# A change to a kernel

A Trainium2 kernel in Tile. Each change is traced through the code before it is run; then its result is given, and at the end why.

## The inputs

From the reference program:

~~~python
D_MODEL = 1024
BATCH = 1
SEQ = 256
DEPTH = 2
GRID_W = 64
CTX_LEN = 256
EPS = 1e-6
N_MOD = 6
SSD_HEADS = 16
SSD_HEAD_DIM = 64
SSD_INNER = SSD_HEADS * SSD_HEAD_DIM
SSD_GROUPS = 4
SSD_STATE = 128
SSD_CONV = 5
SSD_CHUNK = 128
SSD_BC = SSD_GROUPS * SSD_STATE
SSD_CONV_DIM = SSD_INNER + 2 * SSD_BC
SSD_STATE_COLS = SSD_CONV_DIM + 2 * SSD_HEADS
CF_CH = 1024
CF_KERNEL = 31
AB_IN = SSD_INNER + SSD_STATE_COLS + 2 * CF_CH
AB_OUT = SSD_INNER + CF_CH
HG_HEADS = 8
HG_DK = 128
HG_DV = D_MODEL // HG_HEADS
HG_KEY = HG_HEADS * HG_DK
HG_VAL = HG_HEADS * HG_DV
HG_CHUNK = 64
HG_IN = HG_KEY + 2 * HG_VAL + 2 * HG_KEY
N_EXPERTS = 16
N_EXPERT_GROUPS = 4
EXPERTS_PER_GROUP = N_EXPERTS // N_EXPERT_GROUPS
TOP_K = 2
D_EXPERT = 512
N_EVEN = (DEPTH + 1) // 2
N_ODD = DEPTH // 2
kernel_name = "hybrid_ssd_conformer_hgrn2_moe_dit"
~~~

The reference program's inputs, by name, type and shape:

~~~text
x: float32 [1, 256, 1024]
c: float32 [1, 1024]
ctx: float32 [1, 256, 1024]
c_ctx: float32 [1024]
mod_w: float32 [2, 1024, 6144]
mod_b: float32 [2, 6144]
norm_mix_g: float32 [2, 1024]
norm_ffn_g: float32 [2, 1024]
router_w: float32 [1024, 16]
router_b: float32 [16]
moe_w_gate: float32 [2, 16, 1024, 512]
moe_w_up: float32 [2, 16, 1024, 512]
moe_w_down: float32 [2, 16, 512, 1024]
ab_w_in: float32 [1, 1024, 5152]
ssd_conv_w: float32 [1, 5, 2048]
ssd_conv_b: float32 [1, 2048]
ssd_dt_bias: float32 [1, 2, 16]
ssd_a_log: float32 [1, 2, 16]
ssd_d: float32 [1, 16]
ssd_norm_g: float32 [1, 1024]
cf_dw_w: float32 [1, 31, 1024]
cf_dw_b: float32 [1, 1024]
cf_ln_g: float32 [1, 1024]
cf_ln_b: float32 [1, 1024]
ab_w_out: float32 [1, 2048, 1024]
hg_w_in: float32 [1, 1024, 5120]
hg_lb: float32 [2, 1024]
hg_norm_g: float32 [1, 128]
hg_w_out: float32 [1, 1024, 1024]
final_norm_g: float32 [1024]
~~~

## The kernel

This version passes the check below. Parts that the changes do not touch are left out, as marked.

~~~python
from contextlib import ExitStack
import concourse.bass as bass
# ... lines 3 to 8 stand in the diff
ALU = mybir.AluOpType
AX = mybir.AxisListType
PSUM = bass.MemoryType.PSUM
DRAM = bass.MemoryType.DRAM
D = 1024
# ... lines 14 to 17 left out
def bc(ap, shape):
    return ap.to_broadcast(shape)
class Stream:
# ... lines 21 to 24 left out
        self.tiles = {}
        self.loaded = 0
        self.rings = []
    def add(self, key, *src):
        self.index[key] = len(self.plan)
        self.plan.append((key, src))
    def ring(self, pool, depth, name, last=None):
        self.rings.append({"pool": pool, "depth": depth, "name": name, "used": 0,
                           "end": len(self.plan) if last is None else self.index[last] + 1})
        self.fill()
    def fill(self):
# ... lines 36 to 52 left out
    def done(self, key):
        self.tiles.pop(key)[1]["used"] -= 1
        self.fill()
def build(tc, I, out, dbg=None, stop=None, marks=None):
    nc = tc.nc
    ctx = ExitStack()
    def mark(label):
        if marks is not None:
            marks.append((label, int(nc.get_next_instruction_name()[2:])))
    PE, DV, SC, GP, SY = nc.tensor, nc.vector, nc.scalar, nc.gpsimd, nc.sync
    dbg = dbg or {}
    def dump(name, ap):
        if name in dbg:
            GP.dma_start(dbg[name], ap)
    def mm(o, l, r, start=True, stop=True):
        PE.matmul(o, l, r, start=start, stop=stop, skip_group_check=True)
    const = ctx.enter_context(tc.tile_pool(name="const", bufs=1))
    ringp = ctx.enter_context(tc.tile_pool(name="ringp", bufs=1))
    wp = ctx.enter_context(tc.tile_pool(name="wp", bufs=2))
    dram = ctx.enter_context(tc.tile_pool(name="dram", bufs=1, space=DRAM))
    ps = ctx.enter_context(tc.tile_pool(name="ps", bufs=1, space=PSUM))
    ctx.enter_context(tc.manual_schedule())
    NPS = [4, 2]
    def ps_acc():
# ... lines 77 to 84 stand in the diff
    w_in = I["ab_w_in"][0]
    w_out = I["ab_w_out"][0]
    hw_in = I["hg_w_in"][0]
    hw_out = I["hg_w_out"][0]
    def plan_mod(l, b):
        for kh in range(2):
            S.add(("mod", l, b, kh), rows(I["mod_w"][l], 512 * kh, 4, 512 * b, 512))
# ... lines 92 to 103 left out
    for b in (0, 2, 1, 3):
        plan_mod(0, b)
    CV_AT = {1: 0, 4: 1, 6: 2}
    def plan_cvg(i):
        S.add(("cvg", i), rows(w_in, 0, 8, CV0 + 128 * i, 128), rows(w_in, 0, 8, CG0 + 128 * i, 128))
    for i in range(8):
        S.add(("xbc", i), rows(w_in, 0, 8, XBC0 + 256 * ((i + 4) % 8), 256))
# ... lines 111 to 123 stand in the diff
        for hf in range(2):
# ... lines 125 to 132 stand in the diff
                for j in (2 * hb, 2 * hb + 1):
                    S.add(("hq", j), rows(hw_in, 0, 8, 256 * j, 256))
            else:
                for kh in range(2):
                    S.add(("hb", b, kh), rows(hw_in, 512 * kh, 4, 512 * b, 512))
    for b in (2, 3):
        for kh in range(2):
            S.add(("hb", b, kh), rows(hw_in, 512 * kh, 4, 512 * b, 512))
    for hf in range(2):
# ... lines 142 to 145 left out
    tmpc = stt.enter_context(tc.tile_pool(name="tmpc", bufs=1, side="right"))
# ... lines 147 to 149 left out
    xld = []
    for t in range(4):
        x = tmpc.tile([128, D], F32, name=f"xld{t}")
        SC.dma_start(x, (I["ctx"] if t < 2 else I["x"])[0, 128 * (t % 2):128 * (t % 2) + 128, :])
        xld.append(x)
# ... lines 155 to 173 left out
    GP.iota(jp, pattern=[[1, 128]], base=0, channel_multiplier=-1)
# ... lines 175 to 195 left out
    dskip = bcast_load("dskip", I["ssd_d"][0], 16)
# ... lines 197 to 202 left out
        DV.tensor_scalar(t, jp, 0.0, None, op0=op)
        return t
    ident = mask("ident", ALU.is_equal)
    mU = mask("mU", ALU.is_ge)
    mL = mask("mL", ALU.is_le)
    mSU = mask("mSU", ALU.is_gt)
    mSL = mask("mSL", ALU.is_lt)
# ... lines 210 to 228 left out
    def par(name, i=0, n=1):
        o = where[name] + i
        return pcolf[:, o:o + n]
    modc = [const.tile([128, 48, 2], F32, name=f"modc{l}") for l in range(2)]
    def mod_block(l, b):
        acc = ps_acc()
        for kh in range(2):
            w = S.get(("mod", l, b, kh))
            for k in range(4):
                mm(acc[32 * k:32 * k + 32], sT[:, 4 * kh + k, :], w[:, k, :], kh == 0, kh == 1)
            S.done(("mod", l, b, kh))
        sb = wp.tile([128, 512], F32, name="modsb", tag="tmp", bufs=2)
        SC.activation(sb, acc, AF.Copy)
        def fin():
            p = ps_tr()
            for c in range(4):
                mm(p[:, 2 * c:2 * c + 2], sb[:, 128 * c:128 * c + 128], qsel)
            DV.tensor_tensor(modc[l][:, 4 * b:4 * b + 4, :], p[:, 0:8].rearrange("p (c i) -> p c i", i=2),
                             bc(par("mod_b", 48 * l + 4 * b, 4)[:, :, None], [128, 4, 2]), op=ALU.add)
        return fin
    A1 = [const.tile([128, 8, 2], F32, name=f"A1{l}") for l in range(2)]
    A4 = [const.tile([128, 8, 2], F32, name=f"A4{l}") for l in range(2)]
    def mod_gain(dst, l, v, gname, k0=0, n=8):
# ... lines 252 to 254 left out
        for hf in range(2):
# ... lines 256 to 260 left out
    wsrc = [ctx.enter_context(tc.tile_pool(name="wbase", bufs=1))]
    npiece = [0]
    def prep(w, scale=None, eng=None):
# ... lines 264 to 266 left out
        hi = pool.tile([128, 1024], F32R, name="wh", tag="wh", bufs=2)
        lo = pool.tile([128, 1024], F32R, name="wl", tag="wl", bufs=2)
# ... lines 269 to 279 left out
    class Pieces:
# ... lines 281 to 286 left out
        def get(self, i):
# ... lines 288 to 292 left out
            return self.got.pop(i)
    def piece(key, i, last, **kw):
        def f():
            w = S.get(key)
            if w.shape[1] == 8:
                v = w[:, :, 128 * i:128 * i + 128]
            else:
                v = w[:, 2 * i:2 * i + 2, :]
            r = prep(v, **{k: (x() if k == "eng" else x) for k, x in kw.items()})
            if last:
                S.done(key)
            return r
        f.key = key
        return f
    mark("norm")
    stack_m = ExitStack()
    mid = stack_m.enter_context(tc.tile_pool(name="mid", bufs=1))
    stack_ea = ExitStack()
# ... lines 311 to 317 stand in the diff
        SC.activation(r, r, AF.Sqrt)
        DV.reciprocal(r, r)
# ... lines 320 to 326 stand in the diff
    xT0 = []
    def transposed(src, k):
        p = ps_tr()
        for t in range(4):
            PE.transpose(p[:, 128 * t:128 * t + 128], src[t](k), ident)
        return p
    for k in range(8):
        p = transposed([lambda k, x=x: x[:, 128 * k:128 * k + 128] for x in xld], k)
        x = cc(name="xT0")
        SC.activation(x, p, AF.Copy)
        xT0.append(x)
    def to_channels(p, k, gain, shift, hi, lo, perm=False):
        tmp = wp.tile([128, 512], F32, name="tmp", tag="tmp", bufs=2)
        SC.activation(tmp[:, 0:256], p[:, 0:256], AF.Identity, scale=gain[:, k, 1:2], bias=shift[:, k, 1:2])
        if perm:
            SC.activation(tmp[:, 256:512].rearrange("p (c r) -> p r c", r=4),
                          p[:, 256:512].rearrange("p (r c) -> p r c", r=4),
                          AF.Identity, scale=gain[:, k, 0:1], bias=shift[:, k, 0:1])
        else:
            SC.activation(tmp[:, 256:512], p[:, 256:512], AF.Identity, scale=gain[:, k, 0:1], bias=shift[:, k, 0:1])
        DV.tensor_copy(hi[:, k], tmp)
        DV.tensor_tensor(lo[:, k], tmp, hi[:, k].bitcast(F32), op=ALU.subtract)
    hpool = tc.tile_pool(name="ea", bufs=1, side="right")
# ... lines 350 to 357 left out
    eap = stack_ea.enter_context(hpool)
    hh = eap.tile([128, 8, 512], F32R, name="hh")
    hl = eap.tile([128, 8, 512], F32R, name="hl")
    for hf in range(2):
# ... lines 362 to 388 left out
    def merged(a, b):
        ta, tb = sum(x[0] for x in a), sum(x[0] for x in b)
        r, i, j, ca, cb = [], 0, 0, 0.0, 0.0
        while i < len(a) or j < len(b):
# ... lines 393 to 396 left out
            else:
                cb += b[j][0]
                r.append(b[j])
                j += 1
        return r
    def cm_gemm(acc, w, hh, hl, n=512, c0=0):
        h, l = w
        for k in range(8):
            mm(acc[:, 0:n], h[:, k], hh[:, k, c0:c0 + n], k == 0, False)
            mm(acc[:, 0:n], h[:, k], hl[:, k, c0:c0 + n], False, False)
        for k in range(8):
            mm(acc[:, 0:n], l[:, k], hh[:, k, c0:c0 + n], False, k == 7)
    UL = 602
    NU = 2
    co = [None] * 8
    def rows79(t, o):
        a = t[:, o:o + 64]
        return bass.AP(tensor=a.tensor, offset=a.offset, ap=[list(a.ap[0]), [79, 4], [1, 64]])
    def cf_evac(i, av, ag):
        while bgq and bgq[0][1] <= i - NU:
            run_bg()
        u = eap.tile([128, UL], F32, name="u", tag="u", bufs=NU)
        GP.memset(u, 0.0)
        sg = eap.tile([128, 512], F32, name="sg", tag="sg", bufs=2)
        SC.activation(sg, ag, AF.Sigmoid)
        DV.tensor_tensor(u[:, 15:271], av[:, 0:256], sg[:, 0:256], op=ALU.mult)
# ... lines 423 to 440 stand in the diff
    later = []
    def run_later():
        for f in later:
            f()
        later.clear()
    def cm_parts(P, n, hh, hl, done):
        def f():
            acc = ps_acc()
            cm_gemm(acc, P.get(n), hh, hl)
# ... lines 450 to 455 stand in the diff
            PA["v"] = acc
        def ga(acc):
            cf_evac(i, PA.pop("v"), acc)
        return cm_parts(P, n, hh, hl, va) + cm_parts(P, n + 1, hh, hl, ga)
    st1 = ExitStack()
    e1 = st1.enter_context(tc.tile_pool(name="e1", bufs=1))
# ... lines 462 to 468 stand in the diff
    def conv5(i, acc):
        x = xin[i % 2]
        SC.activation(x[:, 2:258], acc[:, 0:256], AF.Copy)
        SC.activation(x[:, 260:516], acc[:, 256:512], AF.Copy)
        a = e1.tile([128, 516], F32, name="xa", tag="xa", bufs=2)
        DV.tensor_scalar(a[:, 0:514], x[:, 0:514], par("sc_w", i), par("sc_b", i), op0=ALU.mult, op1=ALU.add)
        for k in range(1, 5):
            DV.scalar_tensor_tensor(a[:, 0:514], x[:, k:k + 514], par("sc_w", 16 * k + i), a[:, 0:514],
                                    op0=ALU.mult, op1=ALU.add)
        a2 = a.rearrange("p (s c) -> p s c", s=2)[:, :, 0:256]
        if i < 8:
# ... lines 480 to 486 stand in the diff
            for q in range(4):
                SC.activation(T[q][:, g, :], a2[:, q // 2, 128 * (q % 2):128 * (q % 2) + 128], AF.Silu)
            src = [BT[q][:, g, :] for q in range(4)]
            dst = [Bk[q][:, g, :] for q in range(4)]
        def fin():
            if i >= 12:
                return
            p = ps_tr()
            for q in range(4):
                PE.transpose(p[:, 128 * q:128 * q + 128], src[q], ident)
            for q in range(4):
                SC.activation(dst[q], p[:, 128 * q:128 * q + 128], AF.Copy)
        return fin
    wdz = e1.tile([128, 8, 128], F32, name="wdz")
    GP.memset(wdz, 0.0)
    GP.tensor_copy(wdz[:, :, 0:32], wdt)
    lst = [lambda: prep(wdz)]
    for i in range(8):
        lst += [piece(("xbc", i), 0, False), piece(("xbc", i), 1, True)]
        if i in CV_AT:
            lst += [piece(("cvg", CV_AT[i]), 0, False), piece(("cvg", CV_AT[i]), 1, True)]
    P = Pieces(lst)
    dtT = e1.tile([32, 512], F32, name="dtT")
    def dt_task():
        acc = ps_acc()
# ... lines 512 to 517 left out
    for i in range(8):
# ... lines 519 to 521 left out
        if i in CV_AT:
            tasks += cvg_tasks(CV_AT[i], P, n)
            n += 2
    run_tasks(tasks, 0.6)
    p = ps_tr()
    for t in range(4):
        PE.transpose(p[:, 32 * t:32 * t + 32], dtT[:, 128 * t:128 * t + 128], ident[0:32, 0:32])
# ... lines 529 to 533 left out
    run_later()
    DV.scalar_tensor_tensor(e, xdt, -1.0, xdt, op0=ALU.mult, op1=ALU.max)
    SC.activation(e, e, AF.Exp, scale=-1.0)
    DV.tensor_scalar(mx, xdt, 0.0, None, op0=ALU.max)
    DV.tensor_scalar(zz, e, 2.0, None, op0=ALU.add)
    DV.reciprocal(zz, zz)
    DV.tensor_tensor(zz, zz, e, op=ALU.mult)
    DV.tensor_tensor(z2, zz, zz, op=ALU.mult)
    DV.tensor_scalar(rr, z2, 1.0 / 17, None, op0=ALU.mult)
# ... lines 543 to 550 stand in the diff
    for d in range(2):
        p = ps_tr()
        r = la[:, d].rearrange("p t h -> p (t h)")
# ... lines 554 to 565 stand in the diff
    stack_s = ExitStack()
    sp = stack_s.enter_context(tc.tile_pool(name="sp", bufs=1))
    def stile(name, shape, bufs=1, dt=F32):
        return sp.tile(list(shape), dt, name=name, tag=name, bufs=bufs)
    def heads(x):
        return x.rearrange("p c (b q) -> p (c b) q", q=64)
    def hb(x, d, t, h0=0, n=16):
        return bc(x[:, d, t, h0:h0 + n][:, :, None], [128, n, 64])
    def state_tasks(d, t, Sin, Sout):
        r = []
        for hf in range(2):
            xe = {}
# ... lines 578 to 585 stand in the diff
                    G = 2 * hf + g
                    mm(acc[:, 256 * g:256 * g + 256], Bk[t][:, G, :], xe[g].rearrange("p h q -> p (h q)"))
                o = Sout()[:, 512 * hf:512 * hf + 512]
                if Sin is None:
                    SC.activation(o, acc, AF.Copy)
                else:
                    o3 = o.rearrange("p (h q) -> p h q", q=64)
                    GP.tensor_tensor(o3, Sin()[:, 512 * hf:512 * hf + 512].rearrange("p (h q) -> p h q", q=64),
                                     hb(dec, d, t, 8 * hf, 8), op=ALU.mult)
                    DV.tensor_tensor(o, o, acc, op=ALU.add)
            r += [(0.0, pre), (0.9, f)]
        return r
    SS = {}
    def Sx(name):
        def f():
            if name not in SS:
                SS[name] = stile("S", [128, D], 4)
            return SS[name]
        return f
    TY, CB = {}, {}
    def cb_task(t):
        def f():
            pcb = ps_acc()
            for g in range(4):
                mm(pcb[:, 128 * g:128 * g + 128], BT[t][:, g, :], CT[t][:, g, :])
            CB[t] = []
            for d in range(2):
                c = stile(f"cb{d}", [128, 4, 128])
                DV.tensor_tensor(c, pcb.rearrange("p (g l) -> p g l", g=4),
# ... lines 615 to 708 stand in the diff
            lst += [piece(("cvg", f[1]), 0, False), piece(("cvg", f[1]), 1, True)]
    P = Pieces(lst)
    fill = []
    n = 0
    for f in FILL:
        if f[0] == "cvg":
# ... lines 715 to 721 stand in the diff
    mark("z")
    sto_ = ExitStack()
    og = sto_.enter_context(tc.tile_pool(name="og", bufs=1))
    oh = [og.tile([128, 512], F32R, name=f"oh{c}") for c in range(8)]
    ol = [og.tile([128, 512], F32R, name=f"ol{c}") for c in range(8)]
    pss = ps_y()
    P = Pieces([piece(("z", i), 0, True) for i in range(8)])
    def z_task(i):
        def f():
            acc = ps_acc()
            cm_gemm(acc, P.get(i), hh, hl)
            run_later()
# ... lines 734 to 744 stand in the diff
                later2.append(lambda: [mm(pss[:, t:t + 1], yq[:, 128 * t:128 * t + 128], ones[:, 0:1],
                                          i == 0 and t == 0, i == 7) for t in range(4)])
            later.append(fin)
        return (5.5, f)
    later2 = []
    for i in range(8):
        us, f = z_task(i)
        f()
        while len(later2) > 1:
            later2.pop(0)()
        bg(us, 1.0)
    run_later()
    while later2:
        later2.pop(0)()
    rso = const.tile([128, 4], F32, name="rso")
    DV.tensor_scalar(rso, pss[:, 0:4], 1.0 / D, EPS, op0=ALU.mult, op1=ALU.add)
# ... lines 761 to 767 left out
    xp = ctx.enter_context(tc.tile_pool(name="xp", bufs=1, side="right"))
    X = xp.tile([128, 4, D], F32, name="X")
# ... lines 770 to 772 left out
    op_ = stack_o.enter_context(tc.tile_pool(name="op", bufs=1, side="right"))
    def ch_sum(src, sq=False):
# ... lines 775 to 796 left out
        SC.activation(mus, mu, AF.Copy, scale=1.0 / D)
# ... lines 798 to 829 left out
    for part in (0, 1):
        lst = []
        for hf in range(2):
# ... lines 833 to 836 left out
        P = Pieces(lst)
        o_h, o_l = ((oh, ol), (fh, fl_))[part]
        for hf in range(2):
            accs = tm_gemm(P, 4 * hf, lambda k, t: (o_h[k][:, 128 * t:128 * t + 128], o_l[k][:, 128 * t:128 * t + 128]), 4)
            for t in range(4):
                sl = slice(512 * hf, 512 * hf + 512)
                m = m2r[1 if t < 2 else 0]
                tmp = op_.tile([128, 512], F32, name="otmp", tag="otmp", bufs=2)
# ... lines 845 to 859 left out
    GP.iota(iot, pattern=[[1, 128]], base=0, channel_multiplier=0, allow_small_or_imprecise_dtypes=True)
    tokf = const.tile([128, 4], F32, name="tokf")
    GP.iota(tokf, pattern=[[128, 4]], base=0, channel_multiplier=1, allow_small_or_imprecise_dtypes=True)
# ... lines 863 to 865 left out
        DV.scalar_tensor_tensor(tmp, Xt, r, gain, op0=ALU.mult, op1=ALU.mult)
        DV.tensor_tensor(dst, tmp, shift, op=ALU.add)
    def moe(l, X, streams):
        nt = len(streams)
        T = 128 * nt
        CAP = 96 if nt == 4 else 64
# ... lines 872 to 877 left out
        def mt(name, shape, bufs=1, dt=F32):
            return mp.tile(list(shape), dt, name=name, tag=name, bufs=bufs)
        st2 = ExitStack()
        rp = st2.enter_context(tc.tile_pool(name=f"rp{l}", bufs=1))
# ... lines 882 to 888 left out
        for t in range(nt):
            sq = rp.tile([128, D], F32, name="sq", tag="sq", bufs=2)
            ss = rp.tile([128, 1], F32, name="ss", tag="ss", bufs=2)
# ... lines 892 to 910 left out
        wsrc.append(st3.enter_context(tc.tile_pool(name=f"mw{l}", bufs=1)))
# ... lines 912 to 932 left out
        og = first_max(gs, 4, "og")
# ... lines 934 to 938 left out
        DV.tensor_tensor(f4(ms), f4(sel), og4, op=ALU.mult)
        DV.tensor_tensor(ms, ms, ogb, op=ALU.add)
# ... lines 941 to 953 left out
        DV.tensor_tensor(oo, o1, o2, op=ALU.add)
# ... lines 955 to 1006 left out
        XT = {}
        def stage_b(e):
            hi, lo = mt("xh", [128, 8, CAP], 2, F32R), mt("xl", [128, 8, CAP], 2, F32R)
# ... lines 1010 to 1019 left out
        def gemm3(acc, lhs, P, i0, k0, nk, last):
            for j in range(nk // 2):
                wh, wl = P.get(i0 + j)
                for q in range(2):
                    k = k0 + 2 * j + q
                    a, b = lhs(k)
                    mm(acc[0:CAP], a, wh[:, q], k == 0, False)
                    mm(acc[0:CAP], a, wl[:, q], False, False)
                    mm(acc[0:CAP], b, wh[:, q], False, k == last)
        lst = []
        def pieces_of(*keys):
            for key in keys:
                for i in range(2):
                    lst.append(piece(key, i, i == 1, eng=lambda n=len(lst): GP if n % 4 == 3 else DV))
# ... lines 1034 to 1038 left out
        P = Pieces(lst)
        n = 0
        AG, HT = {}, {}
        def stage_d(e):
            ag, au = AG.pop(e)
            s = mt("sg", [CAP, 512], 2)
            SC.activation(s, ag[0:CAP], AF.Silu)
            DV.tensor_tensor(s, s, au[0:CAP], op=ALU.mult)
            return s
        def stage_t(e, s):
            p = ps_tr()
            for c in range(4):
                PE.transpose(p[:, CAP * c:CAP * c + CAP], s[:, 128 * c:128 * c + 128], ident[0:CAP, 0:CAP])
            hi, lo = mt("ah", [128, 4, CAP], 2, F32R), mt("al", [128, 4, CAP], 2, F32R)
            v = p[:, 0:4 * CAP].rearrange("p (c l) -> p c l", c=4)
            SC.activation(hi, v, AF.Copy)
# ... lines 1055 to 1067 stand in the diff
        stage_b(0)
        sprev = None
        for e in range(NEXP):
            hi, lo = XT.pop(e)
            ag, au = ps_acc(), ps_acc()
            gemm3(ag, lambda k: (hi[:, k], lo[:, k]), P, n, 0, 8, 7)
# ... lines 1074 to 1076 left out
            gemm3(au, lambda k: (hi[:, k], lo[:, k]), P, n, 0, 8, 7)
# ... lines 1078 to 1090 left out
        wsrc.pop()
        mark(f"comb{l}")
        sto = ExitStack()
        ov = sto.enter_context(tc.tile_pool(name=f"ov{l}", bufs=1))
        most = nc.values_load(cnti[0:1, 0:1], min_val=0, max_val=T)
        with tc.If(most > CAP):
            rvD = dram.tile([128, nt * 3, 16], F32, name=f"rvD{l}")
            SY.dma_start(rvD[:, :, :], rv.rearrange("p t i e -> p (t i) e"))
            with tc.For_i(0, NEXP, 1) as e:
# ... lines 1100 to 1106 left out
                for b in range(1, NB):
                    DV.tensor_scalar(col[:, :, 0], col[:, :, 0], -float(CAP), None, op0=ALU.add)
                    ir, ig = slots(lambda t, i: col[:, t, i:i + 1] if isinstance(i, int) else col[:, t, i])
                    gather(xg[0], ig)
                    xT = ov.tile([128, 8, CAP], F32, name="oxT")
                    for hf in range(2):
                        p = ps_tr()
                        for c in range(4):
                            k = 4 * hf + c
                            PE.transpose(p[:, CAP * c:CAP * c + CAP], xg[0][:, 128 * k:128 * k + 128], ident[0:CAP, 0:CAP])
                        SC.activation(xT[:, 4 * hf:4 * hf + 4], p[:, 0:4 * CAP].rearrange("p (c l) -> p c l", c=4), AF.Copy)
                    gu = []
                    for w in ("moe_w_gate", "moe_w_up"):
                        acc = ps_acc()
                        for kh in range(2):
                            wt_ = weights(w, 512 * kh, 4, 0, 512)
                            for k in range(4):
                                mm(acc[0:CAP], xT[:, 4 * kh + k], wt_[:, k], kh == 0 and k == 0, kh == 1 and k == 3)
                        gu.append(acc)
                    s_ = ov.tile([CAP, 512], F32, name="os")
                    SC.activation(s_, gu[0][0:CAP], AF.Silu)
                    DV.tensor_tensor(s_, s_, gu[1][0:CAP], op=ALU.mult)
                    p = ps_tr()
                    for c in range(4):
# ... lines 1131 to 1144 stand in the diff
        m5 = {}
        for i in sorted(set(streams)):
            m5[i] = fp.tile([128, D], F32, name=f"m5{i}")
            row_bcast(m5[i], lambda c, i=i: modc[l][:, 40 + c, i:i + 1])
        for t in range(nt):
            yt = fp.tile([128, 2, D], F32, name="yt", tag="yt", bufs=nt)
# ... lines 1151 to 1154 left out
            DV.tensor_tensor(X[:, t], X[:, t], yt[:, 0], op=ALU.add)
        st.close()
    iot_desc = const.tile([128, 16], F32, name="iot_desc")
    GP.iota(iot_desc, pattern=[[-1, 16]], base=32, channel_multiplier=0, allow_small_or_imprecise_dtypes=True)
    moe(0, X, [1, 1, 0, 0])
    dump("Xmoe0", X)
    if stop == "moe0":
# ... lines 1162 to 1174 stand in the diff
    lbc = const.tile([128, 5, 8], F32, name="lbc")
    h0, h1 = par("hg_lb", 0, 8), par("hg_lb", 8, 8)
    DV.tensor_tensor(lbc[:, 0], h0, h1, op=ALU.max)
    DV.tensor_tensor(lbc[:, 1], h0, lbc[:, 0], op=ALU.subtract)
    DV.tensor_tensor(lbc[:, 2], h1, lbc[:, 0], op=ALU.subtract)
    SC.activation(lbc[:, 1:3], lbc[:, 1:3], AF.Exp)
# ... lines 1181 to 1185 left out
    DV.tensor_tensor(lbc[:, 2], lbc[:, 3], lbc[:, 1], op=ALU.subtract)
# ... lines 1187 to 1189 left out
    def ht(name, shape, bufs=1, dt=F32):
        return hp.tile(list(shape), dt, name=name, tag=name, bufs=bufs)
# ... lines 1192 to 1197 left out
    for d in range(2):
        m = ht(f"mc{d}", [128, 128])
        DV.tensor_tensor(m, (mU, mL)[d], bd, op=ALU.mult)
        mC.append(m)
        m = ht(f"me{d}", [128, 128])
        DV.tensor_tensor(m, (mSL, mSU)[d], bd, op=ALU.mult)
        mE.append(m)
    mG = []
    for d in range(2):
        m = ht(f"mg{d}", [128, 132])
        for c in range(2):
            i = 64 * c + (31, 32)[d]
            DV.tensor_copy(m[:, 128 + c:129 + c], mC[d][:, i:i + 1])
            DV.tensor_scalar(m[:, 64 * c:64 * c + 64], mC[d][:, 64 * c:64 * c + 64], mC[d][:, i:i + 1], None,
                             op0=ALU.subtract)
            DV.tensor_copy(m[:, 130 + c:131 + c], bd[:, 64 * c:64 * c + 1])
        mG.append(m)
    hw = stg.enter_context(tc.tile_pool(name="hw", bufs=1))
    def hwt(name, shape, bufs=1, dt=F32):
        return hw.tile(list(shape), dt, name=name, tag=name, bufs=bufs)
    stx = ExitStack()
    hx = stx.enter_context(tc.tile_pool(name="hx", bufs=1))
    hh = hx.tile([128, 8, 512], F32R, name="hh")
    hl = hx.tile([128, 8, 512], F32R, name="hl")
# ... lines 1222 to 1228 stand in the diff
            DV.tensor_scalar(x[i].rearrange("p h d -> p (h d)"), X[:, t, 512 * i:512 * i + 512], r, None, op0=ALU.mult)
        xn.append(lambda k, x=x: x[k // 4][:, k % 4])
    for k in range(8):
        to_channels(transposed(xn, k), k, A1[1], modc[1][:, 0:8, :], hh, hl, perm=True)
# ... lines 1233 to 1235 left out
    def blk(b):
        return [piece(("hb", b, kh), i, i == 1) for kh in range(2) for i in range(2)]
    mark("hg")
    lst = []
    for hb in range(2):
        lst += blk(4 + hb)
        lst += [piece(("hq", j), i, i == 1) for j in (2 * hb, 2 * hb + 1) for i in range(2)]
        lst += blk(6 + hb) + blk(8 + hb)
    lst += blk(2) + blk(3)
    P = Pieces(lst)
    n = 0
    o_sb = [hwt(f"osb{a}", [128, 8, 128]) for a in range(2)]
    for hb in range(2):
        lbr, lb1 = hwt("lbr", [128, 512]), hwt("lb1", [128, 512])
        for dst, i in ((lbr, 2), (lb1, 4)):
            p = ps_tr()
            for c in range(4):
                PE.transpose(p[:, 128 * c:128 * c + 128], bc(lbc[:, i, 4 * hb + c:4 * hb + c + 1], [128, 128]), ident)
# ... lines 1254 to 1268 left out
        fl = lambda x: x.rearrange("p h d -> p (h d)")
        Sd, kend, qrel, att, em = [], {}, {}, {}, {}
        for d in range(2):
# ... lines 1272 to 1302 left out
            for a in range(2):
# ... lines 1304 to 1307 left out
                SC.activation(fl(x), p, AF.Exp)
                DV.tensor_tensor(x, x, kk[d, t], op=ALU.mult)
                kend[d, t] = x
                pk = ps_tr()
                for h in range(4):
                    PE.transpose(pk[:, 128 * h:128 * h + 128], kk[d, t][:, h], ident)
# ... lines 1314 to 1316 left out
                for hf in range(2):
                    pg = ps_acc()
                    pv = pg[:, 0:264].rearrange("p (h l) -> p h l", h=2)
                    for i in range(2):
                        mm(pv[:, i], lf[d, t][:, 2 * hf + i], mG[d])
                    hs = slice(2 * hf, 2 * hf + 2)
                    SC.activation(qr[:, hs], pv[:, :, 0:128], AF.Exp)
                    SC.activation(kr[:, hs], pv[:, :, 0:128], AF.Exp, scale=-1.0)
                    SC.activation(ee[:, hs], pv[:, :, 128:132], AF.Exp)
                DV.tensor_tensor(qr, qr, q[:, :, 128 * a:128 * a + 128], op=ALU.mult)
                DV.tensor_tensor(kr, kr, pk.rearrange("p (h l) -> p h l", h=4), op=ALU.mult)
                pa = ps_acc()
                for h in range(4):
                    mm(pa[:, 128 * h:128 * h + 128], kr[:, h], qr[:, h])
                x = hwt("w2", [128, 4, 128], 22)
# ... lines 1332 to 1343 stand in the diff
                a, cc_ = divmod(c, 2)
                r0 = 64 * cc_
                sm = hwt("sm", [128, 4, 128], 2)
# ... lines 1347 to 1353 stand in the diff
                        mm(p[:, 128 * h:128 * h + 128], kend[d, 2 + a][r0:r0 + 64, h], v[2 + a][r0:r0 + 64, h])
                    for h in range(4):
                        DV.scalar_tensor_tensor(Sd[d][:, h], Sd[d][:, h], em[d, a][:, h, 2 + cc_:3 + cc_],
# ... lines 1357 to 1367 stand in the diff
        n += 4
        for a in range(2):
            g = hwt("gs", [128, 4, 128], 2)
            SC.activation(g.rearrange("p h d -> p (h d)"), accs[a], AF.Silu)
            DV.tensor_tensor(g, g, bc(hgng[:, None, :], [128, 4, 128]), op=ALU.mult)
            ov = o_sb[a][:, 4 * hf:4 * hf + 4]
            DV.tensor_tensor(ov, ov, g, op=ALU.mult)
# ... lines 1375 to 1377 left out
    hwt = lambda name, shape, bufs=1, dt=F32: tw.tile(list(shape), dt, name=name, tag=name, bufs=bufs)
    mark("out1")
    oth, otl = hwt("oth", [128, 8, 256], dt=F32R), hwt("otl", [128, 8, 256], dt=F32R)
    for k in range(8):
        p = ps_tr()
        for a in range(2):
            PE.transpose(p[:, 128 * a:128 * a + 128], o_sb[a][:, k], ident)
# ... lines 1385 to 1387 left out
        SC.activation(hv, pv, AF.Copy)
        DV.tensor_tensor(lv, pv, hv.bitcast(F32), op=ALU.subtract)
    m2 = hwt("m2", [128, D])
    row_bcast(m2, lambda c: modc[1][:, 16 + c, 0:1])
    P = Pieces([piece(("ho", hf, kh), i, i == 1) for hf in range(2) for kh in range(2) for i in range(2)])
    for hf in range(2):
        accs = tm_gemm(P, 4 * hf, lambda k, t: (oth[:, k, 128 * t:128 * t + 128], otl[:, k, 128 * t:128 * t + 128]), 2)
        for a in range(2):
            sl = slice(512 * hf, 512 * hf + 512)
            tmp = hwt("gs", [128, 512], 2)
# ... lines 1398 to 1407 left out
    with tc.tile_pool(name="fin", bufs=1) as fp:
        fg = fp.tile([128, D], F32, name="fg")
        GP.dma_start(fg, bass.AP(tensor=I["final_norm_g"].tensor, offset=I["final_norm_g"].offset,
                                 ap=[[0, 128], [1, D]]))
        for a in range(2):
            sq = fp.tile([128, D], F32, name="sq", tag="sq", bufs=2)
            ss = const.tile([128, 1], F32, name="ss", tag="ss", bufs=4)
# ... lines 1415 to 1424 left out
_OUTS = [((1, 256, 1024), "float32")]
def kernel(**inputs):
# ... lines 1427 to 1437 left out
    shape, dtype = _OUTS[0]
# ... lines 1439 to 1443 left out
~~~

## The check

Each version is built for the chip and then run in the instruction-level simulator with its race detector on. The run must end, and the outputs must be finite and agree with the reference within bounds. A version can fail by a data race, a semaphore race, a deadlock, NaN or inf, wrong values, a read of memory that it has not written, or a refusal by the build. The simulator fills memory that was never written with NaN and refuses most reads of bytes that still belong to an earlier tile. Tile gives a tile its slot at its first write; tiles of one tag take their slots in the order in which the code first writes them, while other ready work may be reordered; a deadlock over slots is found when the kernel is built.

## Change 1, to the kernel above

~~~diff
--- before.py
+++ after.py
@@ -3,6 +3,7 @@
 import concourse.tile as tile
 from concourse import mybir
 F32 = mybir.dt.float32
+BF16 = mybir.dt.bfloat16
 F32R = mybir.dt.float32r
 I32 = mybir.dt.int32
 AF = mybir.ActivationFunctionType
@@ -77,8 +78,8 @@
         return ps.tile([128, 512], F32, name="acc", tag="acc", bufs=NPS[0])
     def ps_tr():
         return ps.tile([128, 512], F32, name="tr", tag="tr", bufs=NPS[1])
-    def ps_y():
-        return ps.tile([128, 1024], F32, name="y", tag="y", bufs=1)
+    def ps_y(shape=(128, 512), dt=F32):
+        return ps.tile(list(shape), dt, name="y", tag="y", bufs=2)
     S = Stream(nc)
     def rows(ap, r0, n, c0, w):
         return ap[r0:r0 + 128 * n, c0:c0 + w].rearrange("(k p) c -> p k c", p=128)
@@ -111,13 +112,15 @@
         if i in CV_AT:
             plan_cvg(CV_AT[i])
     FILL = []
+    MODS = [("mod", 0, b) for b in range(4, 12)] + [("mod", 1, b) for b in range(12)]
     for i in range(3, 8):
-        FILL += [("cvg", i), ("mod", 2 * i - 2), ("mod", 2 * i - 1)] if i < 7 else [("cvg", i)]
+        FILL.append(("cvg", i))
+        FILL += MODS[5 * (i - 3):5 * (i - 3) + 5] if i < 7 else []
     for f in FILL:
         if f[0] == "cvg":
             plan_cvg(f[1])
         else:
-            plan_mod(0, f[1])
+            plan_mod(f[1], f[2])
     for i in range(8):
         S.add(("z", i), rows(w_in, 0, 8, Z0 + 128 * i, 128))
     for part in (0, 1):
@@ -125,8 +128,6 @@
             for kh in range(2):
                 S.add(("o", part, hf, kh), rows(w_out, 1024 * part + 512 * kh, 4, 512 * hf, 512))
     plan_moe(0)
-    for b in range(12):
-        plan_mod(1, b)
     for hb in range(2):
         for b in (4 + hb, None, 6 + hb, 8 + hb):
             if b is None:
@@ -311,7 +312,7 @@
     def cc(shape=(128, 512), dt=F32, name="cc"):
         return mid.tile(list(shape), dt, name=name, tag="cc", bufs=20)
     def tt(dt=F32, name="tt"):
-        return mid.tile([128, 8, 128], dt, name=name, tag="tt", bufs=4)
+        return mid.tile([128, 4, 128], dt, name=name, tag="tt", bufs=8)
     def rstd_of(ss, n, name):
         r = wp.tile([128, ss.shape[1]], F32, name=name, tag=name, bufs=4)
         DV.tensor_scalar(r, ss, 1.0 / n, EPS, op0=ALU.mult, op1=ALU.add)
@@ -320,7 +321,7 @@
         return r
     for t in range(4):
         ss = const.tile([128, 1], F32, name="ss", tag="ss", bufs=4)
-        SC.activation(ps_y(), xld[t], AF.Square, accum_out=ss)
+        SC.activation(ps_y([128, D], BF16), xld[t], AF.Square, accum_out=ss)
         r = rstd_of(ss, D, "rst")
         DV.tensor_scalar(xld[t], xld[t], r, None, op0=ALU.mult)
     pcols([0, 1])
@@ -423,18 +424,20 @@
         DV.tensor_tensor(rows79(u, 286), av[:, 256:512].rearrange("p (r c) -> p r c", c=64),
                          sg[:, 256:512].rearrange("p (r c) -> p r c", c=64), op=ALU.mult)
         co[i] = cc(name="co")
-        ca = eap.tile([128, 572], F32, name="ca", tag="ca", bufs=1)
+        ca = [eap.tile([128, 572], F32, name="ca", tag="ca", bufs=2) for _ in range(2)]
         def tap(k):
             def f():
                 w = par("cf_w", 8 * k + i)
                 if k == 0:
-                    DV.tensor_scalar(ca, u[:, 0:572], w, par("cf_b", i), op0=ALU.mult, op1=ALU.add)
-                elif k < 30:
-                    DV.scalar_tensor_tensor(ca, u[:, k:k + 572], w, ca, op0=ALU.mult, op1=ALU.add)
+                    DV.tensor_scalar(ca[0], u[:, 0:572], w, par("cf_b", i), op0=ALU.mult, op1=ALU.add)
+                elif k == 1:
+                    DV.tensor_scalar(ca[1], u[:, 1:573], w, None, op0=ALU.mult)
                 else:
-                    DV.scalar_tensor_tensor(co[i][:, 0:256], u[:, 30:286], w, ca[:, 0:256], op0=ALU.mult, op1=ALU.add)
-                    DV.scalar_tensor_tensor(co[i][:, 256:512].rearrange("p (r c) -> p r c", c=64),
-                                            rows79(u, 301), w, rows79(ca, 271), op0=ALU.mult, op1=ALU.add)
+                    DV.scalar_tensor_tensor(ca[k % 2], u[:, k:k + 572], w, ca[k % 2], op0=ALU.mult, op1=ALU.add)
+                if k == 30:
+                    DV.tensor_tensor(co[i][:, 0:256], ca[0][:, 0:256], ca[1][:, 0:256], op=ALU.add)
+                    DV.tensor_tensor(co[i][:, 256:512].rearrange("p (r c) -> p r c", c=64),
+                                     rows79(ca[0], 271), rows79(ca[1], 271), op=ALU.add)
             return f
         for k in range(31):
             bgq.append((len(bgq), i, tap(k)))
@@ -450,6 +453,10 @@
             run_later()
             done(acc)
         return [(5.1, f)]
+    def mod_task(l, b):
+        f = mod_block(l, b)
+        run_later()
+        later.append(f)
     PA = {}
     def cvg_tasks(i, P, n):
         def va(acc):
@@ -462,7 +469,7 @@
     xin = [e1.tile([128, 518], F32, name=f"xin{i}") for i in range(2)]
     for x in xin:
         GP.memset(x, 0.0)
-    xs = [tt(name="xs") for _ in range(4)]
+    xs = [[tt(name="xs") for _ in range(2)] for _ in range(4)]
     BT = [cc([128, 4, 128], name="BT") for _ in range(4)]
     CT = [cc([128, 4, 128], name="CT") for _ in range(4)]
     Bk = [cc([128, 4, 128], name="Bk") for _ in range(4)]
@@ -480,7 +487,7 @@
             t = eap.tile([128, 512], F32, name="xsT", tag="sg", bufs=2)
             SC.activation(t.rearrange("p (s c) -> p s c", s=2), a2, AF.Silu)
             src = [t[:, 128 * q:128 * q + 128] for q in range(4)]
-            dst = [xs[q][:, i, :] for q in range(4)]
+            dst = [xs[q][i // 4][:, i % 4, :] for q in range(4)]
         else:
             g = (i - 8) % 4
             T = BT if i < 12 else CT
@@ -543,8 +550,8 @@
     for c in (15, 13, 11, 9, 7, 5, 3):
         DV.scalar_tensor_tensor(rr, rr, 1.0 / c, z2, op0=ALU.add, op1=ALU.mult)
     DV.scalar_tensor_tensor(rr, rr, 1.0, zz, op0=ALU.add, op1=ALU.mult)
-    sm7 = mid.tile([128, 7, 2, 4, 16], F32, name="sm7")
-    dt, la, ac, nac, eac, dte_, dec = (sm7[:, i] for i in range(7))
+    sm5 = mid.tile([128, 5, 2, 4, 16], F32, name="sm5")
+    dt, la, eac, dte_, dec = (sm5[:, i] for i in range(5))
     DV.scalar_tensor_tensor(dt.rearrange("p d t h -> p (d t h)"), rr, 2.0, mx, op0=ALU.mult, op1=ALU.add)
     for d in range(2):
         DV.tensor_tensor(la[:, d], dt[:, d], bc(anegb[:, None, 16 * d:16 * d + 16], [128, 4, 16]), op=ALU.mult)
@@ -554,12 +561,8 @@
         mm(p[:, 0:64], (mU, mL)[d], r)
         mm(p[:, 64:128], (mSL, mSU)[d], r)
         mm(p[:, 128:192], ones, r)
-        fl = lambda x: x[:, d].rearrange("p t h -> p (t h)")
-        DV.tensor_copy(fl(ac), p[:, 0:64])
-        DV.tensor_scalar(fl(nac), p[:, 0:64], -1.0, None, op0=ALU.mult)
-        SC.activation(fl(eac), p[:, 0:64], AF.Exp)
-        SC.activation(fl(dte_), p[:, 64:128], AF.Exp)
-        SC.activation(fl(dec), p[:, 128:192], AF.Exp)
+        SC.activation(sm5[:, 2:5, d].rearrange("p i t h -> p i (t h)"),
+                      p[:, 0:192].rearrange("p (i x) -> p i x", i=3), AF.Exp)
         DV.tensor_tensor(dte_[:, d], dte_[:, d], dt[:, d], op=ALU.mult)
     st1.close()
     mark("ssd")
@@ -578,8 +581,8 @@
             def pre(hf=hf, xe=xe):
                 for g in range(2):
                     G = 2 * hf + g
-                    xe[g] = stile("xd", [128, 4, 64], 6)
-                    GP.tensor_tensor(xe[g], heads(xs[t])[:, 4 * G:4 * G + 4], hb(dte_, d, t, 4 * G, 4), op=ALU.mult)
+                    xe[g] = stile("xd", [128, 4, 64], 8)
+                    GP.tensor_tensor(xe[g], heads(xs[t][hf])[:, 4 * g:4 * g + 4], hb(dte_, d, t, 4 * G, 4), op=ALU.mult)
             def f(hf=hf, xe=xe):
                 acc = ps_acc()
                 for g in range(2):
@@ -615,94 +618,111 @@
                                  bc((mU, mL)[d][:, None, :], [128, 4, 128]), op=ALU.mult)
                 CB[t].append(c)
         return (0.9, f)
-    G0, G1, G2 = {}, {}, {}
+    G0, G1, G2, G3, YB = {}, {}, {}, {}, {}
+    def st_B(t, g):
+        b = []
+        for d in range(2):
+            x = stile(f"sb{d}", [128, 4, 128])
+            m = (mU, mL)[d]
+            if d:
+                GP.tensor_tensor(x, bc(m[:, None, :], [128, 4, 128]),
+                                 bc(la[:, d, t, 4 * g:4 * g + 4][:, :, None], [128, 4, 128]), op=ALU.mult)
+            else:
+                for r in range(4):
+                    SC.activation(x[:, r], m, AF.Copy, scale=la[:, d, t, 4 * g + r:4 * g + r + 1])
+            b.append(x)
+        G0[t, g] = b
     def st_T(t, g):
-        pF, pB = ps_tr(), ps_tr()
-        for r in range(4):
-            PE.transpose(pB[:, 128 * r:128 * r + 128], bc(ac[:, 1, t, 4 * g + r:4 * g + r + 1], [128, 128]), ident)
-        for r in range(4):
-            PE.transpose(pF[:, 128 * r:128 * r + 128], bc(ac[:, 0, t, 4 * g + r:4 * g + r + 1], [128, 128]), ident)
+        b = G0.pop((t, g))
+        p = ps_tr()
+        for d in range(2):
+            mm(p, (mSL, mSU)[d], b[d].rearrange("p h l -> p (h l)"), d == 0, d == 1)
+        G1[t, g] = p
+    def st_E(t, g):
+        p = G1.pop((t, g))
         sg = stile("seg", [128, 4, 128], 2)
-        for r in range(4):
-            SC.activation(sg[:, r], pB[:, 128 * r:128 * r + 128], AF.Identity, bias=nac[:, 1, t, 4 * g + r:4 * g + r + 1])
-        G0[t, g] = (pF, sg)
-    def st_E(t, g):
-        pF, sg = G0.pop((t, g))
-        for r in range(4):
-            h = 4 * g + r
-            DV.scalar_tensor_tensor(sg[:, r], pF[:, 128 * r:128 * r + 128], ac[:, 0, t, h:h + 1], sg[:, r],
-                                    op0=ALU.subtract, op1=ALU.min)
-        SC.activation(sg, sg, AF.Exp)
+        SC.activation(sg.rearrange("p h l -> p (h l)"), p, AF.Exp)
         xd = []
         for d in range(2):
-            x = stile("xd", [128, 4, 64], 6)
-            GP.tensor_tensor(x, heads(xs[t])[:, 4 * g:4 * g + 4], hb(dt, d, t, 4 * g, 4), op=ALU.mult)
+            x = stile("xd", [128, 4, 64], 8)
+            GP.tensor_tensor(x, heads(xs[t][g // 2])[:, 4 * (g % 2):4 * (g % 2) + 4], hb(dt, d, t, 4 * g, 4), op=ALU.mult)
             xd.append(x)
-        G1[t, g] = (sg, xd)
+        G2[t, g] = (sg, xd)
     def st_M(t, g):
-        sg, xd = G1.pop((t, g))
+        sg, xd = G2.pop((t, g))
         sc = []
         for d in range(2):
             s = stile("sc", [128, 4, 128], 4)
             (GP if d else DV).tensor_tensor(s, sg, bc(CB[t][d][:, g:g + 1, :], [128, 4, 128]), op=ALU.mult)
             sc.append(s)
-        G2[t, g] = (sc, xd)
+        G3[t, g] = (sc, xd)
     def st_Y(t, g):
-        sc, xd = G2.pop((t, g))
-        if g == 0:
-            TY[t] = ps_y()
-        y = TY[t]
-        for r in range(4):
-            h = 4 * g + r
-            for d in range(2):
-                mm(y[:, 64 * h:64 * h + 64], sc[d][:, r, :], xd[d][:, r, :], d == 0, d == 1)
-    def fin_tasks(t, Sf, Sb):
-        xv = heads(xs[t])
+        sc, xd = G3.pop((t, g))
+        if g % 2 == 0:
+            YB[t, g // 2] = ps_y()
+        y = YB[t, g // 2]
+        for d in range(2):
+            for r in range(4):
+                c = 2 * (g % 2) + r // 2
+                mm(y[64 * (r % 2):64 * (r % 2) + 64, 128 * c:128 * c + 128], xd[d][:, r, :], sc[d][:, r, :],
+                   d == 0 and g % 2 == 0 and r < 2, False)
+    YT = {}
+    def off_tasks(t, hf, Sf, Sb):
+        xv = heads(xs[t][hf])
         def f0():
-            GP.tensor_tensor(xv, xv, bc(dskip[:, :, None], [128, 16, 64]), op=ALU.mult)
-            xf = xs[t].rearrange("p c q -> p (c q)")
-            DV.tensor_tensor(xf, TY.pop(t), xf, op=ALU.add)
+            GP.tensor_tensor(xv, xv, bc(dskip[:, 8 * hf:8 * hf + 8, None], [128, 8, 64]), op=ALU.mult)
         r = [(0.0, f0)]
         for d, S_ in ((0, Sf), (1, Sb)):
             if S_ is None:
                 continue
-            for hf in range(2):
-                def f(d=d, S_=S_, hf=hf):
-                    acc = ps_acc()
-                    for g in range(2):
-                        G = 2 * hf + g
-                        mm(acc[:, 256 * g:256 * g + 256], CT[t][:, G, :], S_()[:, 256 * G:256 * G + 256])
-                    off = stile("t2", [128, 8, 64], 2)
-                    DV.tensor_tensor(off, acc.rearrange("p (h q) -> p h q", q=64), hb(eac, d, t, 8 * hf, 8), op=ALU.mult)
-                    yv = xv[:, 8 * hf:8 * hf + 8, :]
-                    GP.tensor_tensor(yv, yv, off, op=ALU.add)
-                r.append((0.9, f))
+            def f(d=d, S_=S_):
+                acc = ps_acc()
+                for g in range(2):
+                    G = 2 * hf + g
+                    mm(acc[:, 256 * g:256 * g + 256], CT[t][:, G, :], S_()[:, 256 * G:256 * G + 256])
+                off = stile("t2", [128, 8, 64], 2)
+                DV.tensor_tensor(off, acc.rearrange("p (h q) -> p h q", q=64), hb(eac, d, t, 8 * hf, 8), op=ALU.mult)
+                GP.tensor_tensor(xv, xv, off, op=ALU.add)
+            r.append((0.9, f))
         return r
-    side = state_tasks(0, 0, None, Sx("f0")) + state_tasks(1, 1, None, Sx("b1"))
+    def id_task(t, hf):
+        def f():
+            y = YB.pop((t, hf))
+            for c in range(4):
+                mm(y[:, 128 * c:128 * c + 128], xs[t][hf][:, c, :], ident, False, c == 3)
+            YT[t, hf] = tt(name="yT")
+            SC.activation(YT[t, hf].rearrange("p c l -> p (c l)"), y, AF.Copy)
+        return (1.0, f)
+    side = state_tasks(1, 1, None, Sx("b1")) + state_tasks(0, 0, None, Sx("f0"))
     side += state_tasks(0, 1, Sx("f0"), Sx("f1")) + state_tasks(1, 0, Sx("b1"), Sx("b0"))
     order = [(t, g) for t in range(4) for g in range(4)]
     carry = {0: (None, Sx("b1")), 1: (Sx("f0"), None), 2: (Sx("f1"), Sx("b3")), 3: (Sx("f2"), Sx("b0"))}
-    for i in range(len(order) + 2):
+    side.insert(0, (0.0, lambda: st_B(0, 0)))
+    for i in range(len(order) + 3):
+        if i < len(order) and order[i][1] == 0:
+            side.append(cb_task(order[i][0]))
         def tick(i=i):
             if 0 <= i - 2 < len(order):
                 st_Y(*order[i - 2])
             if i < len(order):
                 st_T(*order[i])
-        def tock(i=i):
             if 0 <= i - 1 < len(order):
                 st_M(*order[i - 1])
             if i < len(order):
                 st_E(*order[i])
-        side.append((1.8, tick))
-        if 0 <= i - 1 < len(order) and order[i - 1][1] == 0:
-            side.append(cb_task(order[i - 1][0]))
-        side.append((0.0, tock))
-        if 0 <= i - 2 < len(order) and order[i - 2][1] == 3:
-            t = order[i - 2][0]
-            side += fin_tasks(t, *carry[t])
-            if t == 1:
-                side += state_tasks(1, 3, Sx("b0"), Sx("b3"))
-                side += state_tasks(0, 2, Sx("f1"), Sx("f2"))
+            if i + 1 < len(order):
+                st_B(*order[i + 1])
+        side.append((3.0, tick))
+        for hf in range(2):
+            t, k = divmod(i - 2 * hf, 4)
+            if k == 2 and 0 <= t < 4:
+                side += off_tasks(t, hf, *carry[t])
+            if k == 3 and 0 <= t < 4:
+                side.append(id_task(t, hf))
+        if i == 6:
+            side += state_tasks(1, 3, Sx("b0"), Sx("b3"))
+        if i == 8:
+            side += state_tasks(0, 2, Sx("f1"), Sx("f2"))
     lst = []
     for f in FILL:
         if f[0] == "cvg":
@@ -715,7 +735,7 @@
             fill += cvg_tasks(f[1], P, n)
             n += 2
         else:
-            fill.append((2.0, lambda b=f[1]: later.append(mod_block(0, b))))
+            fill.append((3.3, lambda f=f: mod_task(f[1], f[2])))
     run_tasks(merged(fill, side), 0.8)
     run_later()
     stack_s.close()
@@ -734,11 +754,10 @@
             sz = og.tile([128, 512], F32, name="sz", tag="sz", bufs=2)
             SC.activation(sz, acc, AF.Silu)
             def fin():
-                p = ps_tr()
+                yq = og.tile([128, 512], F32, name="yq", tag="yq", bufs=2)
                 for t in range(4):
-                    PE.transpose(p[:, 128 * t:128 * t + 128], xs[t][:, i, :], ident)
-                yq = og.tile([128, 512], F32, name="yq", tag="yq", bufs=2)
-                DV.tensor_tensor(sz, p, sz, op=ALU.mult)
+                    sl = slice(128 * t, 128 * t + 128)
+                    DV.tensor_tensor(sz[:, sl], sz[:, sl], YT[t, i // 4][:, i % 4, :], op=ALU.mult)
                 SC.activation(yq, sz, AF.Square)
                 SC.activation(oh[i], sz, AF.Copy)
                 DV.tensor_tensor(ol[i], sz, oh[i].bitcast(F32), op=ALU.subtract)
@@ -1055,13 +1074,12 @@
             DV.tensor_tensor(lo, v, hi.bitcast(F32), op=ALU.subtract)
             HT[e] = (hi, lo)
         def stage_e(e, n):
-            y = ps_y()
             hi, lo = HT.pop(e)
-            for hf in range(2):
-                gemm3(y[:, 512 * hf:512 * hf + 512], lambda k: (hi[:, k], lo[:, k]), P, n + 2 * hf, 0, 4, 3)
             o = mt("yo", [CAP, D], 2)
             for hf in range(2):
-                SC.activation(o[:, 512 * hf:512 * hf + 512], y[0:CAP, 512 * hf:512 * hf + 512], AF.Copy)
+                y = ps_y()
+                gemm3(y, lambda k: (hi[:, k], lo[:, k]), P, n + 2 * hf, 0, 4, 3)
+                SC.activation(o[:, 512 * hf:512 * hf + 512], y[0:CAP], AF.Copy)
             scatter(o, IR.pop(e))
         stage_a(0)
         stage_a(1)
@@ -1131,14 +1149,13 @@
                         PE.transpose(p[:, CAP * c:CAP * c + CAP], s_[:, 128 * c:128 * c + 128], ident[0:CAP, 0:CAP])
                     aT = ov.tile([128, 4, CAP], F32, name="oaT")
                     SC.activation(aT, p[:, 0:4 * CAP].rearrange("p (c l) -> p c l", c=4), AF.Copy)
-                    y = ps_y()
+                    o = ov.tile([CAP, D], F32, name="oy")
                     for hf in range(2):
                         wt_ = weights("moe_w_down", 0, 4, 512 * hf, 512)
+                        y = ps_y()
                         for k in range(4):
-                            mm(y[0:CAP, 512 * hf:512 * hf + 512], aT[:, k], wt_[:, k], k == 0, k == 3)
-                    o = ov.tile([CAP, D], F32, name="oy")
-                    for hf in range(2):
-                        SC.activation(o[:, 512 * hf:512 * hf + 512], y[0:CAP, 512 * hf:512 * hf + 512], AF.Copy)
+                            mm(y[0:CAP], aT[:, k], wt_[:, k], k == 0, k == 3)
+                        SC.activation(o[:, 512 * hf:512 * hf + 512], y[0:CAP], AF.Copy)
                     scatter(o, ir)
         sto.close()
         fp = st.enter_context(tc.tile_pool(name=f"fp{l}", bufs=1))
@@ -1162,13 +1179,6 @@
         ctx.close()
         return
     mark("mod1")
-    pf = None
-    for b in range(12):
-        f = mod_block(1, b)
-        if pf:
-            pf()
-        pf = f
-    pf()
     mod_gain(A1, 1, 1, "mix_g")
     mod_gain(A4, 1, 4, "ffn_g")
     mark("norm1")
@@ -1222,7 +1232,7 @@
     xn = []
     for t in range(4):
         ss = const.tile([128, 1], F32, name="ss", tag="ss", bufs=4)
-        SC.activation(ps_y(), X[:, t], AF.Square, accum_out=ss)
+        SC.activation(ps_y([128, D], BF16), X[:, t], AF.Square, accum_out=ss)
         r = rstd_of(ss, D, "rst")
         x = [hwt("w2", [128, 4, 128], 22) for _ in range(2)]
         for i in range(2):
@@ -1332,12 +1342,11 @@
                 DV.tensor_tensor(x, pa.rearrange("p (h l) -> p h l", h=4), bc(mC[d][:, None, :], [128, 4, 128]),
                                  op=ALU.mult)
                 qrel[d, a], att[d, a], em[d, a] = qr, x, ee
-        y = ps_y()
-        yv = y.rearrange("p (a h d) -> p a h d", a=2, h=4)
+        yv = [ps_y([128, 4, 128]) for _ in range(2)]
         for a in range(2):
             for d in range(2):
                 for h in range(4):
-                    mm(yv[:, a, h], att[d, a][:, h], v[2 + a][:, h], d == 0 and h == 0, False)
+                    mm(yv[a][:, h], att[d, a][:, h], v[2 + a][:, h], d == 0 and h == 0, False)
         for step in range(4):
             for d in range(2):
                 c = step if d == 0 else 3 - step
@@ -1347,7 +1356,7 @@
                 for h in range(4):
                     SC.activation(sm[:, h], Sd[d][:, h], AF.Copy, scale=em[d, a][:, h, cc_:cc_ + 1])
                 for h in range(4):
-                    mm(yv[r0:r0 + 64, a, h], qrel[d, a][:, h, r0:r0 + 64], sm[:, h], False, False)
+                    mm(yv[a][r0:r0 + 64, h], qrel[d, a][:, h, r0:r0 + 64], sm[:, h], False, False)
                 if step < 3:
                     p = ps_acc()
                     for h in range(4):
@@ -1357,11 +1366,11 @@
                                                 p[:, 128 * h:128 * h + 128], op0=ALU.mult, op1=ALU.add)
         for a in range(2):
             sq = hwt("sm", [128, 4, 128], 2)
-            SC.activation(sq, yv[:, a], AF.Square)
+            SC.activation(sq, yv[a], AF.Square)
             ss = hwt("ss4", [128, 4], 2)
             DV.tensor_reduce(ss, sq, axis=AX.X, op=ALU.add)
             r = rstd_of(ss, 128, "rst4")
-            DV.tensor_tensor(o_sb[a][:, 4 * hb:4 * hb + 4], yv[:, a], bc(r[:, :, None], [128, 4, 128]), op=ALU.mult)
+            DV.tensor_tensor(o_sb[a][:, 4 * hb:4 * hb + 4], yv[a], bc(r[:, :, None], [128, 4, 128]), op=ALU.mult)
     mark("gate1")
     for hf in range(2):
         accs = tm_gemm(P, n, lhs_in(2), 2)
~~~

### Trace

1. Hunks in order.
- BF16 is added. `ps_y` goes from one [128,1024] F32 slot (2 banks) to tag "y", bufs=2, one bank each.
- MODS/FILL and the plan move the layer-1 `mod` blocks into the SSD filler.
- `tt` goes from 4 slots of [128,8,128] to 8 of [128,4,128].
- The Square sink becomes a BF16 PSUM tile, here and before "hg".
- `ca` becomes two accumulators, with taps split even and odd.
- `mod_task` is new. `xs` becomes 4x2 tiles, and `dst` follows.
- sm7 becomes sm5, with one fused Exp.
- "xd" goes from 6 to 8 slots.
- SSD stages are rewritten: st_B, st_T, st_E, st_M, st_Y, off_tasks, id_task, and a new placement of `cb_task`.
- The z stage reads `YT` instead of transposing `xs`.
- stage_e, the overflow loop and the hg part use one-bank `y` tiles. The mod1 loop goes.

2. PSUM space. `NPS = [4, 2]` gives 4 "acc" + 2 "tr" banks. Tag "y" gives 2, and a BF16 [128,1024] tile is 2048 bytes, one bank. The total is 8 of 8, so it fits.

3. Is the BF16 sink legal? `SC.activation(ps_y([128, D], BF16), xld[t], AF.Square, accum_out=ss)` has ScalarE write a 2-byte dtype to PSUM. The Trainium skill's page on PSUM says such writes need a 4-byte dtype, that the compiler back end refuses one at a static address, and that otherwise the bytes come out wrong. The bytes are never read, and `ss` is F32, summed from fp32 results, so values are safe. Whether this check's build applies that verifier is not printed. A refusal stays possible.

4. Filler. MODS has 8 + 12 = 20 blocks. Slices for i = 3..6 are 0:5, 5:10, 10:15 and 15:20, so all are taken. `plan_mod(f[1], f[2])` and `mod_task(f[1], f[2])` agree. `mod_task` runs the older closures and appends its own `fin`; the last one is flushed by the `run_later()` in the first GEMM task of ("cvg", 7), which ends FILL. modc[1] is therefore written before `mod_gain(A1, 1, ...)`.

5. Taps. k=0 writes ca[0], k=1 writes ca[1], k=2..30 accumulate into ca[k % 2]. Tap 30 is even, adds to ca[0], then the two sums are added. Offset 30+271 = 301 matches the old read. Two "ca" tiles per i with bufs=2: the next pair's first writes follow tap 30 of the previous i in `bgq` order. That closes.

6. Segment sums. jp is column minus partition, so mSL[k,s] means s<k and mU[k,l] means k<=l. The d=0 product sums la over s<k<=l; d=1 with mSU and mL sums over l<=k<s. At most one is nonempty for any (s,l), and the diagonal gives exp(0)=1. `p` is 512 F32 columns, one bank; start is d==0 only. The fused Exp fills sm5 indices 2, 3, 4 from columns 0, 64, 128, matching eac, dte_, dec.

7. st_Y flags. For g even, d=0, r=0 starts at partitions 0-63 and r=1 at 64-127, which clears the bank's bits in quadrants 0-1 and 2-3. r=2 and 3, and g odd, find clear bits in their columns and overwrite; d=1 accumulates. `id_task` adds xs transposed without start, onto set bits. Head 4g+r lands in block 2(g%2)+r//2, half r%2, which agrees with the `xs` layout.

8. In-place `xs`. off_tasks(t,0) is at i=4t+2, after st_E(t,1) at i=4t+1; off_tasks(t,1) is at 4t+4, after st_E(t,3). State tasks on t=0,1 come first of all. (1,3) at i=6 precedes off_tasks(3,0) at 14, and (0,2) at 8 precedes off_tasks(2,0) at 10. No raw value is read after scaling.

9. "tt" slots. Eight `xs` tiles fill all 8. yT(0,0) is first written after the four matmuls that are the last reads of xs[0][0], so a slot is free by then. Each `id_task` frees one and takes one.

10. Tags in `sp` with program order per tick: st_Y(i-2), st_T(i), st_M(i-1), st_E(i), st_B(i+1).
- "sb0"/"sb1", bufs=1: st_T(i) reads the old pair before st_B(i+1) writes. Closed.
- "seg", 2: st_M(i-1) reads before st_E(i) writes. Closed.
- "xd": two from i-1, two from i, two in a state task, six of 8.
- "cb0"/"cb1": `c = stile(f"cb{d}", [128, 4, 128])` uses the default `bufs=1`. Who reads the old one last?

11. Old placement: `cb_task(t)` went in at i-1 = 4t, i.e. i = 4t+1. The last reader of CB[t-1], st_M(t-1,3), ran in the tock at i = 4t, earlier. New placement: `if i < len(order) and order[i][1] == 0: side.append(cb_task(order[i][0]))` stands before `side.append((3.0, tick))` at i = 4t.
- i=0: cb_task(0) writes both slots for the first time; tick 0 reads none.
- i=1, 2, 3: st_M reads CB[0] for g=0, 1, 2.
- i=4: cb_task(1) first writes a new cb0 and cb1. Then tick 4 runs `st_M(*order[i - 1])`, order[3] = (0,3), which still reads `CB[0][d][:, g:g + 1, :]` at g=3.
The dict keeps CB[0] alive by key, so the reader holds the old tile, not the new one.

12. Does anything move st_M(0,3) in front? Side order within `merged` is by index; its branch for `a` is left out, but the printed branch appends b[j] in sequence. The body runs under `tc.manual_schedule()`. On DVE the stream is: multiply `pcb` into new cb0, then later `s = sg * CB[0][0]`. VectorE's queue is strict FIFO by the Trainium skill's page on TensorE. The first needs the sole "cb0" slot, released only after the second; the second stands behind the first on the same queue. For cb1, DVE writes and GpSimd reads later in tick 4, but cb0 has already closed the cycle. Exact semantics of manual_schedule are not printed; only a scheduler that hoists the reader would escape. The same pattern recurs at i=8 and i=12.

13. Remaining places. stage_e and the overflow loop take a `y` per hf and evacuate it in the same trip. hg holds two `y` tiles at once, two slots. `pss` holds one slot during z. In hg each yv[a] starts once at d=0, h=0, full 128 partitions; the later h find clear bits, and later 64-row matmuls add. The z product reads YT[t, i//4][:, i%4], channel by token, the orientation of `sz`. No fault there.

14. Weighing. The fault of steps 11-12 is met when slots are assigned at build: a new tile in a one-slot tag is first written while the old tile has a read still to come on the same engine. The BF16 PSUM sink could bring a refusal, but that depends on an unseen check. The forecast is a deadlock over the "cb0" slot at i=4, found when the kernel is built.

Verdict before the run: it deadlocks (chance of passing: 8 in 100).

### Result

The version deadlocked.

~~~text
DeadlockException: Deadlock detected!
Tile wring_2103 (needed by I-2104, InstDMACopy from kernel.py::47) is waiting for a slot of tag 'wring' (without tag= or offset=, a tile's tag is its name) of pool 'ringp' (bufs=3); all of that tag's slots are held by wring_1908, wring_1914, wring_1938.
Tile cb0_1986 (needed by I-1987, InstTensorTensor from kernel.py::617) is waiting for a slot of tag 'cb0' (without tag= or offset=, a tile's tag is its name) of pool 'sp' (bufs=1); all of that tag's slots are held by cb0_1698.
If the tiles on a line above must be live at the same time, raise bufs= for their tag or give some of them another tag.
  line 1449, in kernel: with _tile.TileContext(nc) as tc:
~~~

## Trying a fix

Steps 10 to 12 found this fault. The message's cb0_1986, first written by I-1987 at kernel.py::617, is the tile of cb_task(1), and cb0_1698 is that of cb_task(0), still to be read by st_M(0,3) in tick 4. The wring line is likely the weight ring stalled behind that queue.

~~~diff
--- before.py
+++ after.py
@@ -700,6 +700,4 @@
     side.insert(0, (0.0, lambda: st_B(0, 0)))
     for i in range(len(order) + 3):
-        if i < len(order) and order[i][1] == 0:
-            side.append(cb_task(order[i][0]))
         def tick(i=i):
             if 0 <= i - 2 < len(order):
@@ -714,4 +712,6 @@
                 st_B(*order[i + 1])
         side.append((3.0, tick))
+        if i < len(order) and order[i][1] == 0:
+            side.append(cb_task(order[i][0]))
         for hf in range(2):
             t, k = divmod(i - 2 * hf, 4)
~~~

With cb_task(t) after tick 4t, st_M(t-1,3) has issued its last reads of both old tiles, and st_M(t,0) reads the new ones only in tick 4t+1. No slot or byte is added. The four "S" slots and two "y" slots also close in program order. What remains is what the deadlock could hide: the BF16 PSUM sink, and the layer-1 bias columns being loaded before the earlier mod blocks. Chance of passing: 84 in 100.

The patched version was refused by the build.

~~~text
DOES NOT COMPILE: (Activation: I-157)Source Kernel "kernel:"File "kernel.py",line 324 [INTERNAL_ERROR] [NCC_IBIR311] Only Matmult and Memset instructions can write BF16 outputs to PSUM
[cut]
~~~

### A second try, on top of the first

The first fault is gone: the slots now close, and a refusal that the deadlock hid shows. NCC_IBIR311, at line 324, says that only Matmult and Memset may write BF16 to PSUM. That line is the change's `SC.activation(ps_y([128, D], BF16), xld[t], AF.Square, accum_out=ss)`, the risk step 3 left open. The BF16 dtype squeezed 1024 columns into one 2048-byte bank; the visible trace is cut after it. The same slip stands before "hg" with `X[:, t]`. In F32 the row needs 4096 bytes, two banks, while a "y" slot has one and all eight banks are taken. A repair has to keep the sink F32 within one bank. So each row is squared in two halves of 512 columns, each with its own F32 accumulator, and the two sums are added before `rstd_of`.

~~~diff
--- before.py
+++ after.py
@@ -322,5 +322,8 @@
     for t in range(4):
         ss = const.tile([128, 1], F32, name="ss", tag="ss", bufs=4)
-        SC.activation(ps_y([128, D], BF16), xld[t], AF.Square, accum_out=ss)
+        ss2 = const.tile([128, 1], F32, name="ss2", tag="ss", bufs=4)
+        for half, acc_ in enumerate((ss, ss2)):
+            SC.activation(ps_y(), xld[t][:, 512 * half:512 * half + 512], AF.Square, accum_out=acc_)
+        DV.tensor_tensor(ss, ss, ss2, op=ALU.add)
         r = rstd_of(ss, D, "rst")
         DV.tensor_scalar(xld[t], xld[t], r, None, op0=ALU.mult)
@@ -1233,5 +1236,8 @@
     for t in range(4):
         ss = const.tile([128, 1], F32, name="ss", tag="ss", bufs=4)
-        SC.activation(ps_y([128, D], BF16), X[:, t], AF.Square, accum_out=ss)
+        ss2 = const.tile([128, 1], F32, name="ss2", tag="ss", bufs=4)
+        for half, acc_ in enumerate((ss, ss2)):
+            SC.activation(ps_y(), X[:, t, 512 * half:512 * half + 512], AF.Square, accum_out=acc_)
+        DV.tensor_tensor(ss, ss, ss2, op=ALU.add)
         r = rstd_of(ss, D, "rst")
         x = [hwt("w2", [128, 4, 128], 22) for _ in range(2)]
~~~

Both ScalarE sinks now write F32 into one bank, and no printed PSUM write is BF16 any more. The "ss" tag has four slots and each trip holds two, both freed after the add and the first use, so no slot cycle and no new bytes arise. Only the rounding of the sum moves. A fault in the new SSD stages or in the earlier layer-1 mod blocks could still show in the run. Chance of passing: 84 in 100.

The patched version passed the check.

The passing run confirms both moves together; the patched version was not run on a chip. The deadlock and the refusal are cured, and the wring wait went with cb0, as the first try called likely. "A repair has to keep the sink F32 within one bank" is too strong: the sink is never read, so SBUF would do. `cb_task` loses its start ahead of the tick. The hunk before "hg" was not tested alone.

## Why change 1 failed

The deciding rule for the deadlock is that a one-slot tag is held until the old tile's last access, as the message and the code show. Before the change, `cb_task` stood between tick and tock at i = 4t+1, after the tock at 4t that held the last read.

The second rule is the one that step 3 took from the skill's PSUM page: a ScalarE write to PSUM needs a 4-byte dtype, even into a sink that nothing reads. Before the change the sink was F32, in a "y" slot of two banks.

On a chip. The build stops while the instructions are being ordered, so no program exists and nothing reaches a chip.

The trace in hindsight. Steps 10 to 12 decided the deadlock.

The trace and the first try both take it that `run_tasks` and the left-out branch of `merged` keep the order of `side`. Those lines are not printed; the message and the passing run agree with it.

Step 12 leaned on unprinted `manual_schedule` behaviour; the result settles that the reader was not hoisted.

Step 3's doubt is settled too: this check's build does apply the verifier, and it refused the BF16 sink once the deadlock was out of the way. The patched version squares each row in two F32 halves.

To carry over. When a change moves the first write of a tile relative to software-pipelined stages, run the first trip where its tag must reuse a slot. Check that no access still to come to the tile in that slot stands behind the new first write, either on the same engine's queue under `manual_schedule` or through work that waits on that write. Check the dtype of each PSUM write as well, even one that nothing reads.
